# Attention loop: a third buffer for the transposed probabilities in the gain region, value products and output copies issued in pairs, and a later load of the second FFN gain row

A Trainium2 kernel in raw Bass, reviewed for correctness before it was run.

## The reference

~~~python
import jax, jax.numpy as jnp
from jax import lax
import numpy as np
D_MODEL = 1024
BATCH = 1
SEQ = 1024
DEPTH = 2
N_A_LAYERS = DEPTH // 2
N_B_LAYERS = DEPTH - N_A_LAYERS
POOL_WINDOWS = (2, 4, 8, 16)
N_POOL_GROUPS = len(POOL_WINDOWS)
POOL_GROUP = D_MODEL // N_POOL_GROUPS
HEAD_DIM = 64
N_HEADS = D_MODEL // HEAD_DIM
N_KV_HEADS = 4
GQA_GROUP = N_HEADS // N_KV_HEADS
WINDOW = 128
BLOCK = 128
ROPE_THETA = 10000.0
D_FF = ((8 * D_MODEL + 3 * 256 - 1) // (3 * 256)) * 256
PLE_DIM = 256
RMS_EPS = 1e-6
NEG_INF = -1e30
kernel_name = "yoco_pool_swa_sink_hybrid"
def rms_norm(x, g):
    xf = x.astype(jnp.float32)
    y = xf * lax.rsqrt(jnp.mean(xf * xf, axis=-1, keepdims=True) + RMS_EPS)
    return (y * g.astype(jnp.float32)).astype(x.dtype)
def rope_tables(seq):
    inv = 1.0 / (ROPE_THETA ** (jnp.arange(0, HEAD_DIM, 2, dtype=jnp.float32) / HEAD_DIM))
    ang = jnp.arange(seq, dtype=jnp.float32)[:, None] * inv[None, :]
    return jnp.cos(ang), jnp.sin(ang)
def apply_rope(x, cos, sin):
    xf = x.astype(jnp.float32)
    half = HEAD_DIM // 2
    x1, x2 = xf[..., :half], xf[..., half:]
    c = cos[None, :, None, :]
    s = sin[None, :, None, :]
    return jnp.concatenate([x1 * c - x2 * s, x2 * c + x1 * s], axis=-1).astype(x.dtype)
def multiscale_pool(x, w_pool, pool_scale):
    b, s, _ = x.shape
    xf = x.astype(jnp.float32).reshape(b, s, N_POOL_GROUPS, POOL_GROUP)
    cs = jnp.cumsum(xf, axis=1)
    t = jnp.arange(s)
    pooled = []
    for g, w in enumerate(POOL_WINDOWS):
        csg = cs[:, :, g]
        lower = jnp.concatenate([jnp.zeros((b, w, POOL_GROUP), jnp.float32), csg[:, :s - w]], axis=1)
        cnt = jnp.minimum(t + 1, w).astype(jnp.float32)[None, :, None]
        pooled.append((csg - lower) / cnt - xf[:, :, g])
    pooled = jnp.stack(pooled, axis=2).astype(x.dtype)
    y = jnp.einsum('bsgc,gcd->bsgd', pooled, w_pool).reshape(b, s, D_MODEL)
    return y * pool_scale
def sliding_window_sink_attention(q, k, v, sinks):
    b, s = q.shape[0], q.shape[1]
    nb = s // BLOCK
    qb = q.reshape(b, nb, BLOCK, N_KV_HEADS, GQA_GROUP, HEAD_DIM)
    def band(t):
        tb = t.reshape(b, nb, BLOCK, N_KV_HEADS, HEAD_DIM)
        prev = jnp.concatenate([jnp.zeros_like(tb[:, :1]), tb[:, :-1]], axis=1)
        return jnp.concatenate([prev, tb], axis=2)
    kb, vb = band(k), band(v)
    scores = jnp.einsum('bnqkgd,bnskd->bnkgqs', qb, kb).astype(jnp.float32) * (HEAD_DIM ** -0.5)
    blk = jnp.arange(nb)[:, None, None] * BLOCK
    qpos = blk + jnp.arange(BLOCK)[None, :, None]
    kpos = blk - BLOCK + jnp.arange(2 * BLOCK)[None, None, :]
    diff = qpos - kpos
    valid = (diff >= 0) & (diff < WINDOW) & (kpos >= 0)
    scores = jnp.where(valid[None, :, None, None], scores, NEG_INF)
    sink = sinks.astype(jnp.float32).reshape(N_KV_HEADS, GQA_GROUP)[None, None, :, :, None, None]
    sink = jnp.broadcast_to(sink, scores.shape[:-1] + (1,))
    probs = jax.nn.softmax(jnp.concatenate([scores, sink], axis=-1), axis=-1)[..., :-1]
    out = jnp.einsum('bnkgqs,bnskd->bnqkgd', probs.astype(v.dtype), vb)
    return out.reshape(b, s, N_HEADS * HEAD_DIM)
def swiglu(x, w_gate, w_up, w_down):
    return (jax.nn.silu(x @ w_gate) * (x @ w_up)) @ w_down
def setup_inputs(seed: int = 0) -> dict:
    key = jax.random.key(seed)
    ks = jax.random.split(key, 20)
    f32 = jnp.float32
    def nrm(k, shape, fan_in):
        return jax.random.normal(k, shape, f32) * (fan_in ** -0.5)
    def gain(k, shape):
        return 1.0 + 0.05 * jax.random.normal(k, shape, f32)
    return {
        "x": jax.random.normal(ks[0], (BATCH, SEQ, D_MODEL), f32),
        "p": jax.random.normal(ks[1], (DEPTH, BATCH, SEQ, PLE_DIM), f32),
        "mix_pre_g": gain(ks[2], (DEPTH, D_MODEL)),
        "mix_post_g": gain(ks[3], (DEPTH, D_MODEL)),
        "ffn_pre_g": gain(ks[4], (DEPTH, D_MODEL)),
        "ffn_post_g": gain(ks[5], (DEPTH, D_MODEL)),
        "pool_w": nrm(ks[6], (N_A_LAYERS, N_POOL_GROUPS, POOL_GROUP, POOL_GROUP), POOL_GROUP),
        "pool_scale": 1.0 + 0.1 * jax.random.normal(ks[7], (N_A_LAYERS, D_MODEL), f32),
        "kv_norm_g": gain(ks[8], (D_MODEL,)),
        "w_k": nrm(ks[9], (D_MODEL, N_KV_HEADS * HEAD_DIM), D_MODEL),
        "w_v": nrm(ks[10], (D_MODEL, N_KV_HEADS * HEAD_DIM), D_MODEL),
        "w_q": nrm(ks[11], (N_B_LAYERS, D_MODEL, N_HEADS * HEAD_DIM), D_MODEL),
        "w_o": nrm(ks[12], (N_B_LAYERS, N_HEADS * HEAD_DIM, D_MODEL), N_HEADS * HEAD_DIM),
        "sinks": 0.5 * jax.random.normal(ks[13], (N_B_LAYERS, N_HEADS), f32),
        "w_ff_gate": nrm(ks[14], (DEPTH, D_MODEL, D_FF), D_MODEL),
        "w_ff_up": nrm(ks[15], (DEPTH, D_MODEL, D_FF), D_MODEL),
        "w_ff_down": nrm(ks[16], (DEPTH, D_FF, D_MODEL), D_FF),
        "ple_norm_g": gain(ks[17], (DEPTH, D_MODEL)),
        "w_ple_gate": nrm(ks[18], (DEPTH, D_MODEL, D_MODEL), D_MODEL),
        "w_ple_proj": nrm(ks[19], (DEPTH, PLE_DIM, D_MODEL), PLE_DIM),
    }
def reference(x, p, mix_pre_g, mix_post_g, ffn_pre_g, ffn_post_g, pool_w, pool_scale,
              kv_norm_g, w_k, w_v, w_q, w_o, sinks, w_ff_gate, w_ff_up, w_ff_down,
              ple_norm_g, w_ple_gate, w_ple_proj):
    b, s, _ = x.shape
    cos, sin = rope_tables(s)
    h = x
    k_shared = None
    v_shared = None
    for i in range(DEPTH):
        hn = rms_norm(h, mix_pre_g[i])
        if i < N_A_LAYERS:
            m = multiscale_pool(hn, pool_w[i], pool_scale[i])
        else:
            j = i - N_A_LAYERS
            q = apply_rope((hn @ w_q[j]).reshape(b, s, N_HEADS, HEAD_DIM), cos, sin)
            m = sliding_window_sink_attention(q, k_shared, v_shared, sinks[j]) @ w_o[j]
        h = h + rms_norm(m, mix_post_g[i])
        f = swiglu(rms_norm(h, ffn_pre_g[i]), w_ff_gate[i], w_ff_up[i], w_ff_down[i])
        h = h + rms_norm(f, ffn_post_g[i])
        gate = jax.nn.sigmoid(rms_norm(h, ple_norm_g[i]) @ w_ple_gate[i])
        h = h + (p[i] @ w_ple_proj[i]) * gate
        if i == N_A_LAYERS - 1:
            hk = rms_norm(h, kv_norm_g)
            k_shared = apply_rope((hk @ w_k).reshape(b, s, N_KV_HEADS, HEAD_DIM), cos, sin)
            v_shared = (hk @ w_v).reshape(b, s, N_KV_HEADS, HEAD_DIM)
    return h
_drawn_inputs = setup_inputs
def setup_inputs(seed=0):
    import zlib
    import numpy as np
    out = dict(_drawn_inputs(seed))
    spreads = {}
    factors = {'sinks': 8.0, 'ple_norm_g': 6.444}
    for name, (base, spread) in spreads.items():
        noise = np.random.default_rng([zlib.crc32(name.encode()), seed]).standard_normal(out[name].shape)
        drawn = base * np.exp(spread * noise) if base else spread * noise
        out[name] = __import__('jax').numpy.asarray(drawn.astype(out[name].dtype))
    for name, factor in factors.items():
        out[name] = (out[name] * factor).astype(out[name].dtype)
    return out
~~~

## The kernel before

This version passed the check below.

Parts that the change does not touch are left out, as marked.

~~~python
from contextlib import ExitStack
import numpy as np
import concourse.bass as bass
from concourse import mybir
P = 128
F32 = mybir.dt.float32
F32R = mybir.dt.float32r
BF16 = mybir.dt.bfloat16
ALU = mybir.AluOpType
ACT = mybir.ActivationFunctionType
AX = mybir.AxisListType
D = 1024
SEQ = 1024
TILES = SEQ // P
PAIRS = TILES // 2
KD = D // P
HALF = 512
HEAD = 64
HEADS = D // HEAD
KV_HEADS = 4
GQA = HEADS // KV_HEADS
WINDOWS = (2, 4, 8, 16)
LONGEST = max(WINDOWS)
D_FF = 2816
GROUP = 256
GROUPS = D_FF // GROUP
PLE = 256
EPS = 1e-6
NEG = -2.0 ** 103
SLOTS = 6
ORDER = ("A11", "S3", "S2", "A12", "S1", "A22", "S4")
ORDER_FIRST = ("A11", "A12", "S3", "S2", "S1", "A22", "S4")
ORDER_LAST = ("A11", "S3", "S2", "A12", "A22", "S1", "S4")
# ... lines 34 to 58 left out
def trunk(nc, I, out):
    ctx = ExitStack()
    with ctx:
        credited = []
        def sem(name):
            return ctx.enter_context(nc.semaphore(name))
# ... lines 65 to 83 left out
        def sb(name, shape, dt=F32):
            return ctx.enter_context(nc.sbuf_tensor(name, shape, dt))
        def region(name, elements, *uses):
            views = {}
            for use in uses:
                with ExitStack() as inner:
                    for n, shape, dt in use:
                        views[n] = inner.enter_context(nc.sbuf_tensor(n, shape, dt))
            sb(name, [P, elements])
            return views
        H = sb("H", [P, TILES * D])
        ident = sb("ident", [P, P])
        small = sb("small", [P, 64])
        sinks = sb("sinks_row", [P, HEADS])
        def weights(name, shape):
            return [(name + "_hi", shape, F32R), (name + "_lo", shape, F32R)]
        KIB = 256
        placed_at = []
        def at(kib, *tensors):
            placed_at.append(kib)
            return ([(f"below_{len(placed_at)}", [P, kib * KIB], F32)] if kib else []) + list(tensors)
        PIECES = [P, 4, 4, P]
        FORM = [P, 4, P]
        GAIN_VIEWS = region("gain_or_late_activations", D, [("gain", [P, D], F32)], [("act_late", [P, 2, HALF], F32)])
        gain, ACT_LATE = GAIN_VIEWS["gain"], GAIN_VIEWS["act_late"]
        Z = region("Z", 186 * KIB,
                   at(0, *[(f"raw{i}", [P, D], F32) for i in range(SLOTS)], ("xn0", [P, D], F32), ("xn1", [P, D], F32),
                      ("tmp", [P, D], F32)),
                   at(0, ("b11_hi", PIECES, F32R), ("b11_lo", PIECES, F32R), ("t3_lo", PIECES, F32R)),
                   at(16, ("t3_raw", PIECES, F32)),
                   at(24, ("a11_hi", FORM, F32R), ("a11_lo", FORM, F32R), ("a12_hi", FORM, F32R), ("a12_lo", FORM, F32R),
                      ("m7", [P, HALF], F32), ("d_s4_hi", [P, 2 * P], F32R), ("d_s4_lo", [P, 2 * P], F32R),
                      ("t1_hi", PIECES, F32R), ("t2_hi", PIECES, F32R), ("t3_hi", PIECES, F32R), ("t4_hi", PIECES, F32R),
                      ("wd_hi", [P, 7, HALF], F32R), ("wd_lo", [P, 7, HALF], F32R), ("d_ab_hi", [P, 4, 2 * P], F32R),
                      ("b21_hi", PIECES, F32R), ("b21_lo", PIECES, F32R), ("b22_hi", PIECES, F32R), ("b22_lo", PIECES, F32R),
                      ("t1_lo", PIECES, F32R), ("t4_lo", PIECES, F32R), ("t2_lo", PIECES, F32R),
                      ("s2_hi", FORM, F32R), ("s2_lo", FORM, F32R), ("a22_hi", FORM, F32R), ("a22_lo", FORM, F32R),
                      ("s1_hi", FORM, F32R), ("s1_lo", FORM, F32R), ("s3_hi", FORM, F32R), ("s3_lo", FORM, F32R),
                      ("d_ab_lo", [P, 4, 2 * P], F32R), ("d_ac_hi", [P, 2, 2 * P], F32R), ("d_ac_lo", [P, 2, 2 * P], F32R),
                      ("s4_hi", FORM, F32R), ("s4_lo", FORM, F32R), ("a21_raw", FORM, F32)),
                   at(184, *[(n, [P, HEADS], F32) for n in ("sums", "sink_exp", "sinks_placed", "recip", "sums_placed")]),
                   at(26, ("a11_raw", FORM, F32)), at(30, ("a12_raw", FORM, F32)), at(35, ("d_s4_raw", [P, 2 * P], F32)),
                   at(82, ("wd_raw", [P, 7, HALF], F32)), at(158, ("s2_raw", FORM, F32)), at(162, ("a22_raw", FORM, F32)),
                   at(166, ("s1_raw", FORM, F32)), at(170, ("s3_raw", FORM, F32)), at(172, ("d_ab_raw", [P, 4, 2 * P], F32)),
                   at(178, ("d_ac_raw", [P, 2, 2 * P], F32)), at(182, ("s4_raw", FORM, F32)),
                   at(62, ("e_s4_hi", [P, 2 * P], F32R), ("e_s4_lo", [P, 2 * P], F32R), ("e_ac_hi", [P, 2, 2 * P], F32R),
                      ("e_ac_lo", [P, 2, 2 * P], F32R)),
                   at(63, ("e_s4_raw", [P, 2 * P], F32)), at(66, ("e_ac_raw", [P, 2, 2 * P], F32)),
                   at(24, ("up0_last", [P, HALF], F32)),
                   at(156, ("e_ab_hi", [P, 4, 2 * P], F32R), ("e_ab_lo", [P, 4, 2 * P], F32R)),
                   at(160, ("e_ab_raw", [P, 4, 2 * P], F32)),
# ... lines 135 to 155 left out
                   at(164, *[(f"probs{g}", [P, D], F32) for g in range(KV_HEADS)]),
                   at(180, ("post_gain", [P, D], F32)), at(92, ("ple_sig", [P, 2, HALF], F32)),
                   at(180, ("k_rot", [P, KV_HEADS, 2, HEAD], F32), ("rope_a", [P, 256], F32), ("rope_b", [P, 256], F32)),
                   at(180, ("pt1", [P, KD, P], F32)))
        A = B = DD = E = Z
        raw = [Z[f"raw{i}"] for i in range(SLOTS)]
        pool_raw, pool_xn = [Z["pool_raw0"], Z["pool_raw1"]], [Z["pool_xn0"], Z["pool_xn1"]]
        xn, tmp = [Z["xn0"], Z["xn1"]], Z["tmp"]
        xt_hi, xt_lo = [DD["xt0_hi"], DD["xt1_hi"]], [DD["xt0_lo"], DD["xt1_lo"]]
        post_gain = E["post_gain"]
# ... lines 166 to 179 left out
        ps = ctx.enter_context(nc.psum_tensor("ps", [P, 8, HALF], F32))
        def banks(b, n=2):
            return ps[:, b:b + n, :].rearrange("p b c -> p (b c)")
        spill = nc.dram_tensor("residual_spill", (2, P, TILES * D), F32, kind="Internal").ap()
        turned_spill = [nc.dram_tensor(f"turned_{x}_spill", (TILES, P, D), F32, kind="Internal").ap() for x in ("hi", "lo")]
# ... lines 185 to 187 left out
        def quarter(w, j):
            return w.rearrange("(k p) n -> p k n", p=P)[:, 4 * j:4 * j + 4, :]
        BASE, n = {}, 0
        for name, count in (("ple0", 10), ("kv", 4), ("mask", 1), ("q", 8), ("o", 8), ("ple1", 10)):
            BASE[name] = n
            n += count
        raw_loaded = [sem(f"raw_loaded{i}") for i in range(SLOTS)]
        pool_raw_loaded = [sem(f"pool_raw_loaded{j}") for j in range(2)]
        pool_w_hi, pool_w_ready = sem("pool_weight_hi_done"), sem("pool_weights_ready")
        hi_done = sem("weight_hi_done")
        w_ready = sem("weights_ready")
        def loaded(base, j, g=0):
            return raw_loaded[(base + j) % SLOTS], 16 * ((base + j) // SLOTS + 1 + g)
# ... lines 201 to 205 left out
        def load_unit(sp, base, j, src, g=0):
            if not isinstance(g, int) or base + j + 6 * g >= SLOTS:
                sp.wait_ge(w_ready, base + j + 6 * g - SLOTS + 1)
            slot = raw[(base + j) % SLOTS]
            sp.dma_start(shape_of(src, slot), src).then_inc(loaded(base, j)[0], 16)
# ... lines 211 to 214 left out
        def cut_lo(dve, base, j, dst_hi, dst_lo, g=0):
            dve.wait_ge(hi_done, base + j + 6 * g + 1)
            dve.tensor_tensor(dst_lo, shape_of(dst_lo, raw[(base + j) % SLOTS]), dst_hi.bitcast(F32),
                              ALU.subtract).then_inc(w_ready, 1)
        def cut_hi_scaled(act, base, j, dst, columns):
            s, value = loaded(base, j)
# ... lines 221 to 226 left out
        def cut_lo_scaled(dve, base, j, dst_hi, dst_lo, columns):
            dve.wait_ge(hi_done, base + j + 1)
            width = D // len(columns)
            for n, scale in enumerate(columns):
                last = dve.scalar_tensor_tensor(out=dst_lo[:, n, :], in0=raw[(base + j) % SLOTS][:, n * width:(n + 1) * width],
                                                scalar=scale, in1=dst_hi[:, n, :].bitcast(F32), op0=ALU.mult,
                                                op1=ALU.subtract)
            last.then_inc(w_ready, 1)
        def product(pe, out_, lhs, rhs, first, last):
            pe.matmul(out_, lhs[0], rhs[0], start=first, stop=False)
# ... lines 237 to 246 left out
        TURN = ("xn", "turned", "hi", "lo")
        MEAN = ("ssum", "mean", "rstd")
        POST = ("ssum2", "mean2", "rstd2", "scaled", "added")
        EMBED = ("p_hi", "p_lo")
        S = {}
# ... lines 252 to 270 left out
        def inv_rms(pool, s, i, p, sums_, mean_, rstd_, names=("ssum", "mean", "rstd")):
# ... lines 272 to 274 left out
            pool.tensor_tensor(rstd_, mean_, minus_half, ALU.pow).then_inc(s[names[2]][p], 1)
        def normed(dve, s, i, p, row=gain, xn=xn):
            dve.wait_ge(s["rstd"][p], s.done("rstd", i))
            dve.scalar_tensor_tensor(out=xn[p][:, :], in0=H[:, tile(i, p)], scalar=rstd[p], in1=row[:, :],
# ... lines 279 to 351 left out
        FN = {e: sem_c(f"ffn_norm_{e}") for e in ("ssum", "mean", "rstd", "xn", "turned", "hi", "lo", "raw")}
# ... lines 353 to 448 left out
        def column_load(eng, name, src):
            n = ("kv", "q").index(name)
            eng.dma_start(gain[:, 8 * n:8 * n + 8], src.rearrange("(k p) -> p k", p=P), allow_slow_non_contiguous=True).then_inc(gain_loaded, 16)
        GAIN = {"ffn0": 1, "ple0": 2, "kv": 3, "q": 4, "ffn1": 5, "ple1": 6}
        POSTG = {"pool": 1, "ffn0": 2, "o": 3, "ffn1": 4}
# ... lines 454 to 488 left out
        W = {n: (Z[f"{n.lower()}_hi"], Z[f"{n.lower()}_lo"]) for n in ORDER}
        X = {"A11": xb["b11"], "S3": xb["t3"], "S2": xb["t2"], "A12": xb["b21"], "S1": xb["t1"], "A22": xb["t4"],
             "S4": xb["b22"]}
        W_RAW = {n: Z[f"{n.lower()}_raw"] for n in ORDER + ("A21",)}
        m7, up0_last, act_late = Z["m7"], Z["up0_last"], ACT_LATE
        QUARTER = 2 * P
# ... lines 495 to 500 left out
        DA, DA_LAST = act_forms("d"), act_forms("e")
        wd_hi, wd_lo, wd_raw = Z["wd_hi"], Z["wd_lo"], Z["wd_raw"]
        DB = {"A11": 0, "S3": 1, "A12": 2, "S4": 3, "S1": 4, "S2": 5, "A22": 6}
        DOWN = (("S3", 0, 7), ("A11", 0, 4), ("A11", 1, 3), ("S3", 1, 6), ("A12", 0, 4), ("S2", 0, 5), ("A12", 1, 3),
                ("S2", 1, 7), ("S1", 0, 5), ("A22", 0, 6), ("S1", 1, 7), ("S4", 0, 5), ("A22", 1, 3), ("S4", 1, 7))
        ADDS = (("S3", 0, 1, 0), ("S3", 0, 1, 1), ("S3", 1, 1, 0), ("S3", 1, 1, 1), ("A12", 0, 0, 0), ("A12", 1, 0, 0),
                ("S1", 0, 1, 1), ("A22", 0, 1, 0), ("S1", 1, 1, 1), ("S4", 0, 0, 1), ("A22", 1, 1, 0), ("S4", 1, 0, 1))
        F = {
# ... lines 509 to 524 left out
        PRODUCTS, SUMMED = len(DOWN), len(ADDS)
        SUMS = ("S3", "S1", "S2", "S4")
# ... lines 527 to 695 left out
        D_COPIED = (("A12", 0), ("A12", 1), ("S1", 0), ("S1", 1))
# ... lines 697 to 709 left out
        def d_his(act, L, g, h, batches=range(4)):
# ... lines 711 to 713 left out
            for b in batches:
# ... lines 715 to 722 left out
                if b == 2 and h == 1:
                    act.activation(ab[0][:, 2, :], ab[1][:, 2, :], ACT.Copy)
                    act.activation(ab[0][:, 3, :], act_late[:, 1, QUARTER:], ACT.Copy).then_inc(F["d_hi"], 1)
                if b == 3:
                    act.activation(s4[0][:, :], s4[1][:, :], ACT.Copy).then_inc(F["d_hi"], 1)
# ... lines 728 to 887 left out
        def up_second_half(dve, L, g, t):
# ... lines 889 to 892 left out
            if not isinstance(g, int) or g > 0:
                dve.wait_ge(F["d_form"], 4 * (half_of(L, g, 0) - L))
            dve.tensor_tensor(act_late[:, t, :], ps[:, 1, :], m7[:, :], ALU.add).then_inc(F["up1"], 1)
        def up_first_half(dve, L, g, t):
            dve.wait_ge(F["product"], nth("A22", L, g, t))
# ... lines 898 to 1089 left out
        G = {
# ... lines 1091 to 1095 left out
        def ple_pe(pe, L, i, p):
# ... lines 1097 to 1102 left out
            if first_tile:
                for k in range(KD):
                    pe.wait_ge(w_ready, BASE[f"ple{L}"] + k + 1)
                    for c in range(2):
                        last = gate(c, k)
# ... lines 1108 to 1120 left out
            pe.wait_ge(s["p_lo"][p], s.done("p_lo", i))
            pe.wait_ge(w_ready, BASE[f"ple{L}"] + 10)
            for c in range(2):
                pe.wait_ge(g["prod"][c], free(t))
# ... lines 1125 to 1134 left out
        def ple_dve(dve, L, i, p):
            g, s, t = G, S[f"ple{L}"], TILES * L + 2 * i + p
            dve.wait_ge(ple_added[L], 1 + 2 * (2 * i + p))
            for c in range(2):
# ... lines 1139 to 1141 left out
                else:
                    dve.wait_ge(s["used"][p], s.done("used", i))
                dve.tensor_tensor(tmp[:, c * HALF:(c + 1) * HALF], ps[:, 6 + c, :], ple_sig[:, c, :],
                                  ALU.mult).then_inc(g["prod"][c], 1)
            for c in range(2):
                dve.wait_ge(g["prod"][c], done(t))
                dst = H[:, bass.ds((2 * i + p) * D + c * HALF, HALF)]
                dve.tensor_tensor(dst, dst, tmp[:, c * HALF:(c + 1) * HALF], ALU.add).then_inc(ple_added[L], 1)
        def p_load(sp, L, i, p):
            s = S[f"ple{L}"]
# ... lines 1152 to 1231 left out
        def q_pe(pe, i, p, halves):
            t = 2 * i + p
            pe.wait_ge(turned_moved[p], moved(PAIRS + 1 + i))
            for c in halves:
# ... lines 1236 to 1239 left out
                for k in range(KD):
                    if isinstance(i, int) and i == 0 and p == 0:
                        pe.wait_ge(w_ready, BASE["q"] + k + 1)
                    last = product(pe, ps[:, 2 + 2 * p + c, :], [x[p][:, k, :] for x in (xt_hi, xt_lo)],
                                   [x[:, k, c * HALF:(c + 1) * HALF] for x in w_q], k == 0, k == KD - 1)
                last.then_inc(q_out[c] if c == 0 else s_q["used"][p], 1)
        def q_turn(pe, i, p):
# ... lines 1247 to 1253 left out
            for k in range(KD):
                last = pe.transpose(banks(6)[:, k * P:(k + 1) * P], tmp[:, k * P:(k + 1) * P], ident[:, :])
            last.then_inc(q_turned, 1)
        def q_act(act, i, p):
            t = 2 * i + p
            act.wait_ge(q_turned, done(t))
            act.activation(qo[:, bass.ds(t, 1), :].rearrange("p a b -> p (a b)"), banks(6), ACT.Copy).then_inc(q_copied, 1)
        def q_dve(dve, i, p, halves):
            t = 2 * i + p
            for c in halves:
                if c == 0:
                    dve.wait_ge(q_out[0], done(t))
                    if isinstance(i, int) and i == 0 and p == 0:
                        dve.wait_ge(s_kv["rotated"][1], s_kv.done("rotated", PAIRS - 1))
                    dve.wait_ge(q_turned, free(t))
                    dve.wait_ge(q_rot[1], free(t))
                else:
                    dve.wait_ge(s_q["used"][p], s_q.done("used", i))
                    dve.wait_ge(q_rot[0], done(t))
                h8 = ps[:, 2 + 2 * p + c, :].rearrange("p (h d) -> p h d", d=HEAD)
                o8 = tmp[:, c * HALF:(c + 1) * HALF].rearrange("p (h d) -> p h d", d=HEAD)
                ta, tb = [x[:, :].rearrange("p (h d) -> p h d", d=32) for x in (rope_a, rope_b)]
                same = lambda x: x
                rope(dve, 5 * TILES + (2 * t + c) * 5, h8[:, :, 0:32], h8[:, :, 32:64], table("cos", i, p, 8),
                     table("sin", i, p, 8), (o8[:, :, 0:32], same), (o8[:, :, 32:64], same), ta, tb, q_rot[c])
        STEPS_A = TILES * KV_HEADS
        probs = [DD[f"probs{g}"] for g in range(KV_HEADS)]
        pt = [tmp[:, :].rearrange("p (k c) -> p k c", k=KD), E["pt1"]]
        mask = B["mask"]
        neg_sinks_set = sem("neg_sinks_set")
        at_scores, at_neg_max, at_gap = [sem(f"att_{x}") for x in ("scores", "neg_max", "sink_gap")]
        at_probs, at_sum, at_recip, at_normed = [sem(f"att_{x}") for x in ("probs", "sum", "recip", "normed")]
        at_turned, at_pv, at_out = [sem(f"att_{x}") for x in ("p_turned", "pv", "out")]
        at_pt_even, at_pt_odd = [sem(f"att_pt_{x}") for x in ("even", "odd")]
        def scores(pe, n):
            t, g, par = n // 4, n % 4, n % 2
            if g == 0:
                pe.wait_ge(q_copied, 1 + t + 1)
            if n >= 2:
                pe.wait_ge(at_probs, n - 1)
            for m in range(GQA):
                half = slice(HEAD * (m % 2), HEAD * (m % 2 + 1))
                k = GQA // 2 * g + m // 2
                last = pe.matmul(ps[:, 2 * par + m % 2, (m // 2) * 256:(m // 2 + 1) * 256].rearrange("p (b c) -> p b c", b=2),
                                 qo[half, t, k * P:(k + 1) * P], kT[half, t:t + 2, g, :], start=True, stop=True)
            last.then_inc(at_scores, 1)
        def softmax_max(dve, n):
            t, g, par = n // 4, n % 4, n % 2
            gs = slice(GQA * g, GQA * (g + 1))
# ... lines 1303 to 1324 left out
            gs = slice(GQA * (n % 4), GQA * (n % 4 + 1))
            dve.wait_ge(at_probs, n + 1)
            dve.tensor_tensor(placed[:, gs], sums[:, gs], sink_exp[:, gs], ALU.add).then_inc(at_sum, 1)
            dve.wait_ge(at_sum, n + 1)
            dve.reciprocal(recip[:, gs], placed[:, gs]).then_inc(at_recip, 1)
        def softmax_norm(pool, n):
            g = n % 4
            gs = slice(GQA * g, GQA * (g + 1))
            by_head = probs[g][:, :].rearrange("p (h k) -> p h k", h=GQA)
            pool.wait_ge(at_recip, n + 1)
            pool.tensor_tensor(by_head, by_head, recip[:, gs].unsqueeze(2).to_broadcast([P, GQA, 2 * P]), ALU.mult
                               ).then_inc(at_normed, 1)
        def turn_probs(pe, n):
            pe.wait_ge(at_normed, n + 1)
            for k in range(8):
                if n >= 1 and k % 4 == 0:
                    pe.wait_ge((at_pt_even, at_pt_odd)[k // 4], n)
                last = pe.transpose(banks(4)[:, k * P:(k + 1) * P], probs[n % 4][:, k * P:(k + 1) * P], ident[:, :])
            last.then_inc(at_turned, 1)
        def probs_copy_even(dve, n):
            dve.wait_ge(at_turned, n + 1)
            if n >= 2:
                dve.wait_ge(at_pv, n - 1)
            dve.tensor_copy(pt[n % 2][:, 0:4, :].rearrange("p a b -> p (a b)"), ps[:, 4, :]).then_inc(at_pt_even, 1)
        def probs_copy_odd(act, n):
            act.wait_ge(at_turned, n + 1)
            if n >= 2:
                act.wait_ge(at_pv, n - 1)
            act.activation(pt[n % 2][:, 4:8, :].rearrange("p a b -> p (a b)"), ps[:, 5, :], ACT.Copy).then_inc(at_pt_odd, 1)
        def values(pe, n):
            t, g = n // 4, n % 4
            pe.wait_ge(at_pt_even, n + 1)
            pe.wait_ge(at_pt_odd, n + 1)
            if n == 0:
                pe.wait_ge(q_copied, 1 + TILES)
            if n >= 2:
                pe.wait_ge(at_out, n - 1)
            by_block = pt[n % 2].rearrange("p (m b) c -> p m b c", b=2)
            for b in range(2):
                for r in range(2):
                    last = pe.matmul(ps[HEAD * r:HEAD * (r + 1), 6 + g % 2, (g // 2) * 256:(g // 2 + 1) * 256
                                        ].rearrange("p (m c) -> p m c", m=2),
                                     V[:, t + b, g * HEAD:(g + 1) * HEAD], by_block[:, 2 * r:2 * r + 2, b, :],
                                     start=(b == 0), stop=(b == 1))
            last.then_inc(at_pv, 1)
        def att_out(act, n):
            t, g = n // 4, n % 4
            act.wait_ge(at_pv, n + 1)
            act.activation(qo[:, t, g * 256:(g + 1) * 256], ps[:, 6 + g % 2, (g // 2) * 256:(g // 2 + 1) * 256], ACT.Copy
                           ).then_inc(at_out, 1)
        w_o = (A["w_o_hi"], A["w_o_lo"])
        s_o = S["o"]
        EARLY = 2
        def o_hi(act, i, p):
            if isinstance(i, int) and i == 0:
                act.wait_ge(at_turned, STEPS_A)
            act.wait_ge(at_out, 8 * i + 4 * p + 4)
            act.wait_ge(s_o["used"][p], s_o.free("used", i))
            act.activation(xt_hi[p][:, :, :].rearrange("p k c -> p (k c)"),
# ... lines 1384 to 1399 left out
        def o_product(pe, x, p, c, k):
            return product(pe, ps[:, 2 + 2 * p + c, :], [y[:, k, :] for y in x],
                           [y[:, k, c * HALF:(c + 1) * HALF] for y in w_o], k == 0, k == KD - 1)
        def o_pe_first(pe, blocks):
            for k in blocks:
                if k == 0:
                    pe.wait_ge(s_o["lo"][0], s_o.done("lo", 0))
                    pe.wait_ge(at_probs, STEPS_A)
                pe.wait_ge(w_ready, BASE["o"] + k + 1)
                for c in range(2):
                    last = o_product(pe, o_first, 0, c, k)
# ... lines 1411 to 1425 left out
        def _(sp):
# ... lines 1427 to 1478 left out
            def ple_loads(L):
                base, last = BASE[f"ple{L}"], (GROUPS - 1, 1)
                def load_back(j):
                    sp.dma_start(Z[f"back{j}"][:, :], spill[L][:, j * D:(j + 1) * D]).then_inc(F["back"][j], 16)
# ... lines 1483 to 1504 left out
            for j in range(4):
                load_unit(sp, BASE["kv"], j, quarter(I["w_k"] if j < 2 else I["w_v"], j % 2))
            load_unit(sp, BASE["mask"], 0, I["mask_unit"])
            def turned_out(t):
                i, p = t // 2, t % 2
# ... lines 1510 to 1561 left out
        def _(pool):
# ... lines 1563 to 1601 left out
            staggered(pool, [(2, rms("kv"))], head=False)
            for n in range(STEPS_A):
                softmax_norm(pool, n)
                if n == STEPS_A // 2:
                    o_first_hi(pool)
                if n == STEPS_A // 2 + 2:
                    o_first_lo(pool)
            staggered(pool, [(0, first_sums(1)), (-1, fn(1)), (0, rms_post("o"))], head=False, tail=False)
# ... lines 1610 to 1612 left out
        def _(act):
            def gain_row(name, src):
                row_load(act, gain, src, gain_loaded)
            act.dma_start(B["pool_gain"][:, 0:KD], I["mix_pre_g"][0].rearrange("(k p) -> p k", p=P),
                          allow_slow_non_contiguous=True).then_inc(pool_gain_loaded, 16)
# ... lines 1618 to 1620 left out
            def pool_cut(i, p):
# ... lines 1622 to 1625 left out
                row_load(act, post_gain, I["mix_post_g"][0], post_gain_loaded)
                gain_row("ffn0", I["ffn_pre_g"][0])
            pool_square_sum(act, 0, 0)
            staggered(act, [(1, lambda i, p: slot_hi(act, s, i, p)), (2, lambda i, p: pool_normed(act, i, p)),
# ... lines 1630 to 1635 left out
            def ffn(L):
# ... lines 1637 to 1645 left out
                def gate_cut(k):
                    cut_hi(act, BASE[f"ple{L}"], k, w_pg[0][:, k, :])
                def tile_squares(p):
                    act.wait_ge(post_added[L], 1 + p + 1)
# ... lines 1650 to 1663 left out
                act.wait_ge(F["late_form"], 4 * (L + 1))
                gain_row(f"ple{L}", I["ple_norm_g"][L])
                tile_squares(0)
                for j in range(2):
# ... lines 1668 to 1681 left out
                for k in range(2):
                    cut_hi(act, BASE[f"ple{L}"], KD + k, w_pp[0][:, k, :])
                p_hi(act, L, 0, 0)
            def ple(L):
# ... lines 1686 to 1689 left out
                def cuts(i, p):
                    if L == 0 and isinstance(i, int) and i == PAIRS - 1:
                        for j in (2 * p, 2 * p + 1):
                            if j == 0:
                                act.wait_ge(gain_loaded, 16 * GAIN["q"])
                            cut_hi_scaled(act, BASE["kv"], j, kv_dst(j)[0], kv_columns(j))
                staggered(act, [(1, lambda i, p: slot_hi(act, s, i, p)), (1, lambda i, p: p_hi(act, L, i, p)),
                                (2, lambda i, p: square_sum(act, s, i, p, ready)),
# ... lines 1698 to 1701 left out
                for par in range(2):
                    act.wait_ge(S["ple0"]["xn"][par], S["ple0"].done("xn", PAIRS - 1))
                column_load(act, "kv", I["kv_norm_g"])
                column_load(act, "q", I["mix_pre_g"][1])
            def ready(act, i, p):
                act.wait_ge(ple_added[0], 3 + 2 * (2 * i + p))
            def q_cut(i, p):
                if isinstance(i, int) and i == 0 and p == 0:
                    cut_hi(act, BASE["mask"], 0, mask[:, 0, :], columns=slice(0, 2 * P))
                if isinstance(i, int):
                    for k in (2 * (i // 3 * 2 + p), 2 * (i // 3 * 2 + p) + 1):
                        cut_hi_scaled(act, BASE["q"], k, w_q[0][:, k:k + 1, :], gain_columns["q"][k:k + 1])
            kv_parts = [(1, lambda i, p: kv_hi(act, i, p)), (2, at_first(both_gains)),
                        (2, lambda i, p: square_sum(act, s_kv, i, p, ready)),
                        (0, q_cut), (-1, lambda i, p: kv_act(act, i, p))]
            q_parts = [(0, at_last(lambda i, p: softmax_exp(act, 0))),
                       (-1, lambda i, p: q_act(act, i, p))]
            ffn(0)
            ple(0)
            staggered(act, kv_parts, after=q_parts, head=False, tail=False)
            staggered(act, q_parts, before=kv_parts, head=False, tail=False)
            act.wait_ge(w_ready, BASE["q"] + KD)
            gain_row("ffn1", I["ffn_pre_g"][1])
            def o_cut_hi(k):
                cut_hi(act, BASE["o"], k, w_o[0][:, k, :])
            softmax_exp(act, 1)
            act.wait_ge(s_q["used"][1], s_q.done("used", PAIRS - 1))
            for k in range(EARLY):
                o_cut_hi(k)
            q_act(act, PAIRS - 1, 1)
            for n in range(STEPS_A):
                if n + 2 < STEPS_A:
                    softmax_exp(act, n + 2)
                if n == STEPS_A - 1:
                    o_cut_hi(EARLY)
                if n >= 2:
                    att_out(act, n - 2)
                probs_copy_odd(act, n)
            for n in range(STEPS_A - 2, STEPS_A):
                att_out(act, n)
            def o_cuts(i, p):
                for k in range(EARLY + 1, KD):
                    o_cut_hi(k)
            def o_gain(i, p):
                act.wait_ge(at_pv, STEPS_A)
                row_load(act, post_gain, I["mix_post_g"][1], post_gain_loaded)
            staggered(act, [(0, at_first(o_gain)), (0, at_first(o_cuts)), (1, not_first(lambda i, p: o_hi(act, i, p))),
                            (-2, lambda i, p: fn_raw(act, 1, i, p)), (-1, lambda i, p: fn_squares(act, 1, i, p)),
                            (0, at_last(lambda i, p: first_hi(act, 1))),
                            (0, lambda i, p: output_squares(act, s_o, i, p)), (-2, lambda i, p: fn_hi(act, 1, i, p)),
                            (0, first_forms(1))],
                      tail=False, unrolled=True)
            ffn(1)
            ple(1)
        @block.vector
        def _(dve):
            def first_forms(L):
                return at_tile(TILES - 3, lambda i, p: [form_lo(dve, n, L, 0, 0) for n in ("A11", "A12")])
            def fn_parts(L):
                return lambda i, p: fn_lo(dve, L, i, p) if 2 * i + p >= 4 else None
            def fn_late_parts(L):
                return lambda i, p: fn_fourth_form(dve, L, 2 * i + p) if 2 * i + p >= 4 else fn_lo(dve, L, i, p)
            s = s_pool
            def pool_cut(i, p):
                dve.wait_ge(pool_gain_loaded, 16)
                for j in range(2):
                    dve.wait_ge(pool_raw_loaded[j], (32, 16)[j])
                    for k in range(4):
# ... lines 1770 to 1788 left out
            def ffn(L):
# ... lines 1790 to 1804 left out
                def gate_cut(k):
                    cut_lo(dve, BASE[f"ple{L}"], k, *[w[:, k, :] for w in w_pg])
                def between(k):
                    if k == 3:
# ... lines 1809 to 1827 left out
                for k in range(2):
                    cut_lo(dve, BASE[f"ple{L}"], KD + k, *[w[:, k, :] for w in w_pp])
                p_lo(dve, L, 0, 0)
            def ple(L):
                s = S[f"ple{L}"]
                def cuts(i, p):
                    if L == 0 and isinstance(i, int) and i == PAIRS - 1:
                        for j in (2 * p, 2 * p + 1):
                            if j == 0:
                                dve.wait_ge(gain_loaded, 16 * GAIN["q"])
                            cut_lo_scaled(dve, BASE["kv"], j, *kv_dst(j), kv_columns(j))
                def third_tile(i, p):
                    if 2 * i + p == 2:
# ... lines 1841 to 1846 left out
            def q_cut(i, p):
                if isinstance(i, int) and i == 0 and p == 0:
                    dve.wait_ge(hi_done, BASE["mask"] + 1)
                    dve.tensor_copy(mask[:, 1, :], raw[BASE["mask"] % SLOTS][:, 2 * P:4 * P]).then_inc(w_ready, 1)
                if isinstance(i, int):
                    for k in (2 * (i // 3 * 2 + p), 2 * (i // 3 * 2 + p) + 1):
                        cut_lo_scaled(dve, BASE["q"], k, *[w[:, k:k + 1, :] for w in w_q], gain_columns["q"][k:k + 1])
            def tables_ready(i, p):
                dve.wait_ge(consts_loaded, 16 * 3)
                dve.wait_ge(kv_zeroed, 2)
            def first_maximum(i, p):
# ... lines 1858 to 1862 left out
                dve.wait_ge(neg_sinks_set, 2)
                dve.wait_ge(hi_done, BASE["mask"] + 1)
                softmax_max(dve, 0)
            def second_maximum(i, p):
# ... lines 1867 to 1878 left out
            def o_cut_lo(k):
                cut_lo(dve, BASE["o"], k, *[w[:, k, :] for w in w_o])
            def o_cuts(i, p):
                for k in range(EARLY + 1, KD):
                    o_cut_lo(k)
            softmax_max(dve, 2)
            for n in range(STEPS_A):
                if n + 1 < STEPS_A:
                    softmax_recip(dve, n + 1)
                if n + 3 < STEPS_A:
                    softmax_max(dve, n + 3)
                probs_copy_even(dve, n)
                if n + 3 >= STEPS_A:
                    o_cut_lo(n + 3 - STEPS_A)
            def rows_ready(i, p):
                dve.wait_ge(post_gain_loaded, 16 * POSTG["o"])
                dve.wait_ge(gain_loaded, 16 * GAIN["ffn1"])
            staggered(dve, [(0, at_first(o_cuts)), (1, not_first(lambda i, p: o_lo(dve, i, p))),
                            (-1, at_first(rows_ready)), (-1, lambda i, p: add_post(dve, s_o, i, p)),
# ... lines 1898 to 1902 left out
        def _(pe):
# ... lines 1904 to 1936 left out
            kv_parts = [(1, turned(s_kv)), (0, lambda i, p: kv_pe(pe, i, p)), (-1, lambda i, p: kv_turn(pe, i, p))]
            def first_scores(i, p):
                pe.wait_ge(s_kv["lo"][1], s_kv.done("lo", PAIRS - 1))
                scores(pe, 0)
            q_parts = [(0, at_last(first_scores)), (0, lambda i, p: q_pe(pe, i, p, [0])),
                       (-1, lambda i, p: q_turn(pe, i, p)), (0, at_last(lambda i, p: scores(pe, 1))),
                       (0, lambda i, p: q_pe(pe, i, p, [1]))]
            staggered(pe, ple_parts[0], after=kv_parts, head=False, unrolled=True)
            pe.wait_ge(w_ready, BASE["kv"] + 4)
            staggered(pe, kv_parts, after=q_parts, head=False, tail=False)
            staggered(pe, q_parts, before=kv_parts, head=False, tail=False)
            pe.wait_ge(v_copied, TILES)
            scores(pe, 2)
            q_turn(pe, PAIRS - 1, 1)
            scores(pe, 3)
            for n in range(STEPS_A):
                if n == STEPS_A - 1:
                    o_pe_first(pe, range(EARLY))
                turn_probs(pe, n)
                if n + 4 < STEPS_A:
                    scores(pe, n + 4)
                if n >= 1:
                    values(pe, n - 1)
            values(pe, STEPS_A - 1)
            staggered(pe, [(0, lambda i, p: o_pe(pe, i, p))], head=False, tail=False, unrolled=True)
            ffn(1)
            staggered(pe, ple_parts[1], head=False, unrolled=True)
_INS = ["x", "mix_pre_g", "mix_post_g", "ffn_pre_g", "ffn_post_g", "pool_w", "pool_scale", "kv_norm_g", "w_k", "w_v",
        "w_q", "w_o", "sinks", "w_ff_gate", "w_ff_up", "w_ff_down", "ple_norm_g", "w_ple_gate", "w_ple_proj"]
def kernel(**inputs):
    import numpy as _np
    import concourse.bacc as _bacc
    from concourse import mybir as _mybir
    from concourse.bass_utils import run_bass_kernel_spmd as _run
    nc = _bacc.Bacc("TRN2", target_bir_lowering=False, num_devices=1, dynamic_dma_scratch_size=1024)
    arrays = {name: _np.ascontiguousarray(inputs[name]) for name in _INS}
    p = inputs["p"]
    arrays["pT"] = _np.ascontiguousarray(_np.asarray(p).reshape(p.shape[0], SEQ, PLE).transpose(0, 2, 1))
    arrays.update(constants())
    I = {}
    for name, a in arrays.items():
        I[name] = nc.dram_tensor(f"in_{name}", a.shape, _mybir.dt.from_np(a.dtype), kind="ExternalInput").ap()
    out = nc.dram_tensor("out_0", (1, SEQ, D), F32, kind="ExternalOutput").ap()
    trunk(nc, I, out)
# ... lines 1981 to 1983 left out
~~~

## The change

The transposed probabilities now rotate through three buffers instead of two. The third, `pt2`, takes the 4 KiB of the `gain` row, which is idle during attention. With the extra slot the tensor engine issues `values` two steps at a time on odd steps, and the scalar engine issues `att_out` two at a time on even steps, so each engine changes task less often. The `ffn1` gain row, formerly loaded before attention, is now loaded after the last value product.

~~~diff
--- before.py
+++ after.py
@@ -103,9 +103,10 @@
             placed_at.append(kib)
             return ([(f"below_{len(placed_at)}", [P, kib * KIB], F32)] if kib else []) + list(tensors)
         PIECES = [P, 4, 4, P]
         FORM = [P, 4, P]
-        GAIN_VIEWS = region("gain_or_late_activations", D, [("gain", [P, D], F32)], [("act_late", [P, 2, HALF], F32)])
+        GAIN_VIEWS = region("gain_or_late_activations", D, [("gain", [P, D], F32)], [("act_late", [P, 2, HALF], F32)],
+                            [("pt2", [P, KD, P], F32)])
         gain, ACT_LATE = GAIN_VIEWS["gain"], GAIN_VIEWS["act_late"]
         Z = region("Z", 186 * KIB,
                    at(0, *[(f"raw{i}", [P, D], F32) for i in range(SLOTS)], ("xn0", [P, D], F32), ("xn1", [P, D], F32),
                       ("tmp", [P, D], F32)),
@@ -1277,9 +1278,9 @@
                 rope(dve, 5 * TILES + (2 * t + c) * 5, h8[:, :, 0:32], h8[:, :, 32:64], table("cos", i, p, 8),
                      table("sin", i, p, 8), (o8[:, :, 0:32], same), (o8[:, :, 32:64], same), ta, tb, q_rot[c])
         STEPS_A = TILES * KV_HEADS
         probs = [DD[f"probs{g}"] for g in range(KV_HEADS)]
-        pt = [tmp[:, :].rearrange("p (k c) -> p k c", k=KD), E["pt1"]]
+        pt = [tmp[:, :].rearrange("p (k c) -> p k c", k=KD), E["pt1"], GAIN_VIEWS["pt2"]]
         mask = B["mask"]
         neg_sinks_set = sem("neg_sinks_set")
         at_scores, at_neg_max, at_gap = [sem(f"att_{x}") for x in ("scores", "neg_max", "sink_gap")]
         at_probs, at_sum, at_recip, at_normed = [sem(f"att_{x}") for x in ("probs", "sum", "recip", "normed")]
@@ -1342,25 +1343,25 @@
                 last = pe.transpose(banks(4)[:, k * P:(k + 1) * P], probs[n % 4][:, k * P:(k + 1) * P], ident[:, :])
             last.then_inc(at_turned, 1)
         def probs_copy_even(dve, n):
             dve.wait_ge(at_turned, n + 1)
-            if n >= 2:
-                dve.wait_ge(at_pv, n - 1)
-            dve.tensor_copy(pt[n % 2][:, 0:4, :].rearrange("p a b -> p (a b)"), ps[:, 4, :]).then_inc(at_pt_even, 1)
+            if n >= 3:
+                dve.wait_ge(at_pv, n - 2)
+            dve.tensor_copy(pt[n % 3][:, 0:4, :].rearrange("p a b -> p (a b)"), ps[:, 4, :]).then_inc(at_pt_even, 1)
         def probs_copy_odd(act, n):
             act.wait_ge(at_turned, n + 1)
-            if n >= 2:
-                act.wait_ge(at_pv, n - 1)
-            act.activation(pt[n % 2][:, 4:8, :].rearrange("p a b -> p (a b)"), ps[:, 5, :], ACT.Copy).then_inc(at_pt_odd, 1)
+            if n >= 3:
+                act.wait_ge(at_pv, n - 2)
+            act.activation(pt[n % 3][:, 4:8, :].rearrange("p a b -> p (a b)"), ps[:, 5, :], ACT.Copy).then_inc(at_pt_odd, 1)
         def values(pe, n):
             t, g = n // 4, n % 4
             pe.wait_ge(at_pt_even, n + 1)
             pe.wait_ge(at_pt_odd, n + 1)
             if n == 0:
                 pe.wait_ge(q_copied, 1 + TILES)
             if n >= 2:
                 pe.wait_ge(at_out, n - 1)
-            by_block = pt[n % 2].rearrange("p (m b) c -> p m b c", b=2)
+            by_block = pt[n % 3].rearrange("p (m b) c -> p m b c", b=2)
             for b in range(2):
                 for r in range(2):
                     last = pe.matmul(ps[HEAD * r:HEAD * (r + 1), 6 + g % 2, (g // 2) * 256:(g // 2 + 1) * 256
                                         ].rearrange("p (m c) -> p m c", m=2),
@@ -1719,10 +1720,8 @@
             ffn(0)
             ple(0)
             staggered(act, kv_parts, after=q_parts, head=False, tail=False)
             staggered(act, q_parts, before=kv_parts, head=False, tail=False)
-            act.wait_ge(w_ready, BASE["q"] + KD)
-            gain_row("ffn1", I["ffn_pre_g"][1])
             def o_cut_hi(k):
                 cut_hi(act, BASE["o"], k, w_o[0][:, k, :])
             softmax_exp(act, 1)
             act.wait_ge(s_q["used"][1], s_q.done("used", PAIRS - 1))
@@ -1733,19 +1732,21 @@
                 if n + 2 < STEPS_A:
                     softmax_exp(act, n + 2)
                 if n == STEPS_A - 1:
                     o_cut_hi(EARLY)
-                if n >= 2:
-                    att_out(act, n - 2)
+                if n % 2 == 0:
+                    for earlier in range(max(n - 3, 0), n - 1):
+                        att_out(act, earlier)
                 probs_copy_odd(act, n)
-            for n in range(STEPS_A - 2, STEPS_A):
+            for n in range(STEPS_A - 3, STEPS_A):
                 att_out(act, n)
             def o_cuts(i, p):
                 for k in range(EARLY + 1, KD):
                     o_cut_hi(k)
             def o_gain(i, p):
                 act.wait_ge(at_pv, STEPS_A)
                 row_load(act, post_gain, I["mix_post_g"][1], post_gain_loaded)
+                gain_row("ffn1", I["ffn_pre_g"][1])
             staggered(act, [(0, at_first(o_gain)), (0, at_first(o_cuts)), (1, not_first(lambda i, p: o_hi(act, i, p))),
                             (-2, lambda i, p: fn_raw(act, 1, i, p)), (-1, lambda i, p: fn_squares(act, 1, i, p)),
                             (0, at_last(lambda i, p: first_hi(act, 1))),
                             (0, lambda i, p: output_squares(act, s_o, i, p)), (-2, lambda i, p: fn_hi(act, 1, i, p)),
@@ -1954,10 +1955,11 @@
                     o_pe_first(pe, range(EARLY))
                 turn_probs(pe, n)
                 if n + 4 < STEPS_A:
                     scores(pe, n + 4)
-                if n >= 1:
-                    values(pe, n - 1)
+                if n % 2 == 1:
+                    for earlier in range(max(n - 2, 0), n):
+                        values(pe, earlier)
             values(pe, STEPS_A - 1)
             staggered(pe, [(0, lambda i, p: o_pe(pe, i, p))], head=False, tail=False, unrolled=True)
             ffn(1)
             staggered(pe, ple_parts[1], head=False, unrolled=True)
~~~

## The check

The check is the build for the chip, then a run in the instruction-level simulator with its race detector on. The run must end, and the outputs must be finite and agree with the reference within bounds. The ways it can end:

A. it passes
B. a data race: two accesses to the same memory (SBUF, PSUM or DRAM) that nothing orders, a PSUM bank conflict among them
C. a semaphore race: a wait that different increments can meet, or an increment or clear that is not ordered with a wait and can change what the wait sees
D. deadlock or hang: instructions wait on each other for ever, whether the build finds the cycle, the simulator stops, or the run times out
E. NaN or inf turns up in an output or on the way
F. wrong values: finite, but they differ from the reference by more than the check allows
G. a read of memory that was never written or still holds another tile's data, or an access out of bounds
H. the build refuses the kernel: no space, an operand or instruction that the hardware rules do not allow, or a check of the builder such as low-precision accumulation
I. the chip stops the program with an error

## The review, before the run

**Coverage of steps.**
- PE runs `values` for `range(max(n - 2, 0), n)` at odd n. That gives 0 at n=1, then 1,2 at n=3, and so on to 29,30 at n=31, with 31 after the loop.
- ACT runs `att_out` for `range(max(n - 3, 0), n - 1)` at even n. That gives nothing at n=0, 0 at n=2, 1,2 at n=4, and so on to 27,28 at n=30, with 29 to 31 in the tail.
- Both cover 0..31 once and in order, so `at_pv` and `at_out` still count steps.

**Buffer reuse.** `probs_copy_even` and `probs_copy_odd` at step n overwrite the slot that `values(n-3)` read. The wait `at_pv >= n - 2` is exactly the increment of `values(n-3)`. All three places index with `n % 3`.

**Deadlock, even step n on ACT.**
- `att_out(n-2)` needs `values(n-2)`, which is in PE step n-1 behind `turn_probs(n-1)` and `scores(n+3)`.
- `scores(n+3)` needs `softmax_exp(n+1)`, issued in ACT step n-1.
- `values(n-2)` needs `at_pt_odd >= n-1`, which is the copy in ACT step n-2. It also needs `at_out >= n-3`, which is `att_out(n-4)`, also in ACT step n-2.
- On DVE, `probs_copy_even(n)` needs `values(n-3)`. At n=6 that is `values(3)` in PE step 5, already ahead of `turn_probs(6)`.

**Deadlock, end of the loop.**
- `o_pe_first` at n=31 needs `o_cut_lo(1)` from DVE step 30. That step needs `at_pv >= 28`, met in PE step 29.
- `values(31)` needs `at_out >= 30`. `att_out(29)` follows `probs_copy_odd(31)` and needs `values(29)`, which is already issued.
- `o_first_hi` on Pool at n=16 is not shown. If it waits only for tile 0 (`at_out >= 4`), that is met early. With Pool held there, ACT can still reach an `at_out` of 15.

**PSUM.** `values(n)` writes bank 6 + n%2, and from n=2 on `at_out >= n-1` orders it after the last read of that bank. Within a pair the two banks differ. Banks 4 and 5 keep their `at_pt_even`/`at_pt_odd` waits in `turn_probs`.

**First write of `pt2` (n=2).** This place deserves the least trust, because no new wait protects it.
- The `kv` and `q` gain columns are elements 0..15, which DVE's half (0..511) overwrites.
- ACT's reads of them in `cut_hi_scaled` are over, since `cut_lo_scaled` waits on `hi_done`.
- DVE's own reads are closed through PE. The first `q_pe` waits `w_ready >= BASE["q"] + k + 1` for all k before incrementing `q_out[0]`, and `q_dve` waits for that.
- The column DMAs were waited for with `gain_loaded >= 16 * GAIN["q"]`.
- ACT's half (512..1023) last held the `ple0` row. ACT waited for `S["ple0"]["xn"]` on both parities before loading the columns.

**Removed `w_ready` wait on ACT.** It guarded the gain DMA, which has moved. The early `o_cut_hi` calls still follow the wait on `s_q["used"][1]`, which PE raises only after the same `w_ready` values.

**Moved gain load.** `o_gain` waits `at_pv >= STEPS_A`, so every read and write of `pt2` precedes the DMA. It is still the fifth load on `gain_loaded`, and `rows_ready` waits for 80 before the add and norm. No shown code waits for 80 earlier, so the delay closes no cycle. `act_late` is first used in the FFN, after that row.

**Weaker DVE knowledge near the end.** The `at_pv` wait ahead of `o_cut_lo(0..2)` drops by one at each step. This would matter only if `w_o_lo` lay over data that `values` still reads. The old waits did not cover the last value products either, so an overlay on data that those products read would have raced before.

**Shapes and initialisation.** `pt2` is 8 × 128 fp32 = 1024 elements, the size of the region, and a tensor view of the same kind as `pt1`. Both halves are written before `values` reads them. Arithmetic and accumulation order do not change, and no semaphore is added.

**Tail.** Steps 30 and 31 still use `tmp` and `pt1` (30%3=0, 31%3=1), so later reuse of those two buffers is ordered as before.

Chances: A 89%, B 4%, C 1%, D 2%, E 0.5%, F 1.5%, G 0.5%, H 1%, I 0.5%.

Forecast: A.

## The result

The version passed the check. It also gave the right result on a Trainium2 chip.

## An earlier try

An earlier version of this change failed with a data race:

~~~text
RaceCondition: Single-core race (core 0)
WRITE(o_first_hi) without proper synchronization with prior op WRITE(pt2) which is Activation instruction #805, but this WRITE is only synchronized with Activation instructions through #802.
Prior Instruction I-2724 : ACT Activation wait:S[att_pv]>=12 out=[dt.float32@pt2_set+512:[[1024, 128], [1, 512]]] in=[dt.float32@ps_set+2560:[[4096, 128], [1, 512]], 0, 1, 0] func=ActivationFunctionType.Copy  update:S[att_pt_odd]++1
Current Instruction I-1207 :  PL TensorCopy wait:S[att_out]>=4 out=[dt.float32r@o_first_hi_set:[[1024, 128], [1, 1024]]] in=[dt.float32@qo_set:[[8192, 128], [1, 1024]]]  update:S[hi0]++1
~~~

From that version to this one:

~~~diff
--- before.py
+++ after.py
@@ -98,19 +98,20 @@
         def weights(name, shape):
             return [(name + "_hi", shape, F32R), (name + "_lo", shape, F32R)]
         KIB = 256
         placed_at = []
         def at(kib, *tensors):
             placed_at.append(kib)
             return ([(f"below_{len(placed_at)}", [P, kib * KIB], F32)] if kib else []) + list(tensors)
         PIECES = [P, 4, 4, P]
         FORM = [P, 4, P]
-        GAIN_VIEWS = region("gain_or_late_activations", D, [("gain", [P, D], F32)], [("act_late", [P, 2, HALF], F32)])
+        GAIN_VIEWS = region("gain_or_late_activations", D, [("gain", [P, D], F32)], [("act_late", [P, 2, HALF], F32)],
+                            [("pt2", [P, KD, P], F32)])
         gain, ACT_LATE = GAIN_VIEWS["gain"], GAIN_VIEWS["act_late"]
         Z = region("Z", 186 * KIB,
                    at(0, *[(f"raw{i}", [P, D], F32) for i in range(SLOTS)], ("xn0", [P, D], F32), ("xn1", [P, D], F32),
                       ("tmp", [P, D], F32)),
                    at(0, ("b11_hi", PIECES, F32R), ("b11_lo", PIECES, F32R), ("t3_lo", PIECES, F32R)),
                    at(16, ("t3_raw", PIECES, F32)),
                    at(24, ("a11_hi", FORM, F32R), ("a11_lo", FORM, F32R), ("a12_hi", FORM, F32R), ("a12_lo", FORM, F32R),
                       ("m7", [P, HALF], F32), ("d_s4_hi", [P, 2 * P], F32R), ("d_s4_lo", [P, 2 * P], F32R),
                       ("t1_hi", PIECES, F32R), ("t2_hi", PIECES, F32R), ("t3_hi", PIECES, F32R), ("t4_hi", PIECES, F32R),
@@ -150,19 +151,19 @@
                    at(132, *weights("w_kv", [P, KD, 2 * GROUP])),
                    at(100, ("kT", [P, TILES + 1, KV_HEADS, P], F32), ("V", [P, TILES + 1, GROUP], F32),
                       ("mask", [P, 2, 2 * P], F32),
                       ("cos", [P, TILES, 32], F32), ("sin", [P, TILES, 32], F32)),
                    at(36, *weights("w_q", [P, KD, D])), at(36, *weights("w_o", [P, KD, D])),
                    at(132, ("qo", [P, TILES, D], F32)),
                    at(164, *[(f"probs{g}", [P, D], F32) for g in range(KV_HEADS)]),
                    at(180, ("post_gain", [P, D], F32)), at(92, ("ple_sig", [P, 2, HALF], F32)),
                    at(180, ("k_rot", [P, KV_HEADS, 2, HEAD], F32), ("rope_a", [P, 256], F32), ("rope_b", [P, 256], F32)),
-                   at(180, ("pt1", [P, KD, P], F32)), at(24, ("pt2", [P, KD, P], F32)))
+                   at(180, ("pt1", [P, KD, P], F32)))
         A = B = DD = E = Z
         raw = [Z[f"raw{i}"] for i in range(SLOTS)]
         pool_raw, pool_xn = [Z["pool_raw0"], Z["pool_raw1"]], [Z["pool_xn0"], Z["pool_xn1"]]
         xn, tmp = [Z["xn0"], Z["xn1"]], Z["tmp"]
         xt_hi, xt_lo = [DD["xt0_hi"], DD["xt1_hi"]], [DD["xt0_lo"], DD["xt1_lo"]]
         post_gain = E["post_gain"]
         kT, V = B["kT"], B["V"]
         qo = B["qo"]
         ssum, mean, rstd = [[small[:, 2 * n + p:2 * n + p + 1] for p in range(2)] for n in range(3)]
@@ -1272,19 +1273,19 @@
                     dve.wait_ge(q_rot[0], done(t))
                 h8 = ps[:, 2 + 2 * p + c, :].rearrange("p (h d) -> p h d", d=HEAD)
                 o8 = tmp[:, c * HALF:(c + 1) * HALF].rearrange("p (h d) -> p h d", d=HEAD)
                 ta, tb = [x[:, :].rearrange("p (h d) -> p h d", d=32) for x in (rope_a, rope_b)]
                 same = lambda x: x
                 rope(dve, 5 * TILES + (2 * t + c) * 5, h8[:, :, 0:32], h8[:, :, 32:64], table("cos", i, p, 8),
                      table("sin", i, p, 8), (o8[:, :, 0:32], same), (o8[:, :, 32:64], same), ta, tb, q_rot[c])
         STEPS_A = TILES * KV_HEADS
         probs = [DD[f"probs{g}"] for g in range(KV_HEADS)]
-        pt = [tmp[:, :].rearrange("p (k c) -> p k c", k=KD), E["pt1"], E["pt2"]]
+        pt = [tmp[:, :].rearrange("p (k c) -> p k c", k=KD), E["pt1"], GAIN_VIEWS["pt2"]]
         mask = B["mask"]
         neg_sinks_set = sem("neg_sinks_set")
         at_scores, at_neg_max, at_gap = [sem(f"att_{x}") for x in ("scores", "neg_max", "sink_gap")]
         at_probs, at_sum, at_recip, at_normed = [sem(f"att_{x}") for x in ("probs", "sum", "recip", "normed")]
         at_turned, at_pv, at_out = [sem(f"att_{x}") for x in ("p_turned", "pv", "out")]
         at_pt_even, at_pt_odd = [sem(f"att_pt_{x}") for x in ("even", "odd")]
         def scores(pe, n):
             t, g, par = n // 4, n % 4, n % 2
             if g == 0:
@@ -1714,20 +1715,18 @@
             kv_parts = [(1, lambda i, p: kv_hi(act, i, p)), (2, at_first(both_gains)),
                         (2, lambda i, p: square_sum(act, s_kv, i, p, ready)),
                         (0, q_cut), (-1, lambda i, p: kv_act(act, i, p))]
             q_parts = [(0, at_last(lambda i, p: softmax_exp(act, 0))),
                        (-1, lambda i, p: q_act(act, i, p))]
             ffn(0)
             ple(0)
             staggered(act, kv_parts, after=q_parts, head=False, tail=False)
             staggered(act, q_parts, before=kv_parts, head=False, tail=False)
-            act.wait_ge(w_ready, BASE["q"] + KD)
-            gain_row("ffn1", I["ffn_pre_g"][1])
             def o_cut_hi(k):
                 cut_hi(act, BASE["o"], k, w_o[0][:, k, :])
             softmax_exp(act, 1)
             act.wait_ge(s_q["used"][1], s_q.done("used", PAIRS - 1))
             for k in range(EARLY):
                 o_cut_hi(k)
             q_act(act, PAIRS - 1, 1)
             for n in range(STEPS_A):
                 if n + 2 < STEPS_A:
@@ -1740,18 +1739,19 @@
                 probs_copy_odd(act, n)
             for n in range(STEPS_A - 3, STEPS_A):
                 att_out(act, n)
             def o_cuts(i, p):
                 for k in range(EARLY + 1, KD):
                     o_cut_hi(k)
             def o_gain(i, p):
                 act.wait_ge(at_pv, STEPS_A)
                 row_load(act, post_gain, I["mix_post_g"][1], post_gain_loaded)
+                gain_row("ffn1", I["ffn_pre_g"][1])
             staggered(act, [(0, at_first(o_gain)), (0, at_first(o_cuts)), (1, not_first(lambda i, p: o_hi(act, i, p))),
                             (-2, lambda i, p: fn_raw(act, 1, i, p)), (-1, lambda i, p: fn_squares(act, 1, i, p)),
                             (0, at_last(lambda i, p: first_hi(act, 1))),
                             (0, lambda i, p: output_squares(act, s_o, i, p)), (-2, lambda i, p: fn_hi(act, 1, i, p)),
                             (0, first_forms(1))],
                       tail=False, unrolled=True)
             ffn(1)
             ple(1)
         @block.vector
~~~

## Which parts matter

Each of these was run through the same check:

- the change without its part at lines 1346 to 1362 (from `if n >= 2:`) of the kernel before: passed the check
- the change without its part at lines 1723 to 1724 (from `act.wait_ge(w_ready, BASE["q"] + KD)`) of the kernel before: failed with a data race ("RaceCondition: Single-core race (core 0) / WRITE(pt2) without proper synchronization with prior op WRITE(gain) that updates gain_loaded to 80, but this WRITE only waited on gain_loaded >= 64. The prior op is SDMA packets on HWDGE queue of Activation (qActDynamicHW) engines 0,1,2,3,4,5,6,7,8,9,10,11,12,13,14,15 (#7 on engine 0). / Prior Instruction I-2540 : ACT DMACopy wait:S[weights_ready]>=23 out=[dt.float32@gain_set:[[1024, 128], [1, 1024]]] in=[dt.float32@in_ffn_pre_g_set+1024:[[0, 128], [1, 1024]]] queue=qActDynamicHW mode=Copy oob_is_err=True cce_op")

## Why

**Where the third slot lives.** This is what the earlier try got wrong.
- There `pt2` sat in `Z`, declared `at(24, ("pt2", [P, KD, P], F32))`. The raw slots fill 0 to 24 KiB, so that is the place of `xn0`.
- The race detector named Pool's `WRITE(o_first_hi)` against ACT's `WRITE(pt2)`. The declaration of `o_first_hi` is left out, but the report shows that the two overlap.
- The ACT copy waits `S[att_pv]>=12`. With the wait `at_pv >= n - 2` this is n=14, and 14 % 3 = 2 selects `pt2`.
- Pool issues `o_first_hi` after `softmax_norm(16)`. The latest ACT work behind that is `softmax_exp(16)`, issued at the head of ACT step 14.
- After it in that step come `att_out(11)`, `att_out(12)` and the copy. That is three instructions, which agrees with #802 known and #805 not. The body of `softmax_exp` is partly left out, so this matching is an inference.
- The passing version puts `pt2` in `gain_or_late_activations`, a region separate from `Z`. Pool's early write then has nothing in common with it.

**First write of `pt2`, at n=2.** The new home brings its own earlier user, the gain row.
- With the two lines from `act.wait_ge(w_ready, BASE["q"] + KD)` kept, the check failed. `WRITE(pt2)` had only waited on `gain_loaded >= 64`, while the `ffn1` load raises it to 80.
- The reported DMA waits for 23, which is BASE["q"] = 10 + 4 + 1 = 15 plus KD = 8. It is the old early load.
- The 64 is the fourth load, `16 * GAIN["q"]`, so the `kv` and `q` columns are covered. With no wait on that load before the first write of `pt2`, keeping it is a race.

**The moved load.** `o_gain` issues it after `act.wait_ge(at_pv, STEPS_A)`, that is 32. The last user of `pt2` is step 29, so all its reads are over. DVE waits `16 * GAIN["ffn1"]` = 80 in `rows_ready`.

**Slot reuse.** The copies at step n overwrite the slot read by `values(n-3)`, whose increment makes `at_pv` equal to n-2. The wait is exactly that. PE also issues `values(n-3)` ahead of `turn_probs(n)`, in step n-1 at even n and in step n-2 at odd n, so the wait `at_turned >= n + 1` may already order the overwrite. A looser `at_pv` wait was not run. Keeping `n % 2` in `values` alone would read another step's slot (not run).

**Pairing.** In code order at odd n from 3 to 27, PE runs `turn_probs(n)`, `scores(n+4)`, `values(n-2)`, `values(n-1)`.
- `values(n-1)` waits for `at_out >= n - 2`, that is `att_out(n-3)`. ACT issues it at step n-1, before the copy that the same product also needs.
- If ACT at even n also issued `att_out(n-1)`, it would stand before `probs_copy_odd(n)`. PE holds `values(n-1)` in step n+1 behind `turn_probs(n+1)`, which waits for that copy. ACT would wait for PE and PE for ACT (not run).

**PSUM.** The two products of a pair use banks 6 and 7. From n=2 on, `at_out >= n - 1` orders each product after the last copy out of its bank.

**Which parts carry the result.** The change without the three-slot waits and indices passed. The pairing therefore passes the check with two slots as well, and the third slot is not needed for correctness.

**Not settled.** No run tests the slot wait one step looser, the pairing one step further ahead, or the load moved earlier within attention. No timings are shown, so the gain in speed is unknown.

## On a chip

The version gave the right result on a Trainium2 chip, as stated with the result. What a simulator pass leaves open in general is real engine timing: the Trainium skill's page "PSUM — Partial Sum Buffer" says that the chip does not arbitrate accesses to one bank and quadrant, so banks 4 to 7 rely wholly on the waits in the code.

## The review in hindsight

The forecast was right. The deciding step was naming the "First write of `pt2` (n=2)" as the least trusted place and closing it with the column loads at `gain_loaded >= 16 * GAIN["q"]`. The bound on the moved load, `at_pv >= STEPS_A`, closed the other end. The run that kept the early load failed at a write of `pt2`, and its message shows the 64 that the review relied on.

One step was thinner than the code allowed. `o_first_hi` was examined only for deadlock, though the earlier try shows that the danger was memory: Pool is not ordered behind ACT's copies there. The review placed `pt2` in the gain region but never said that this region is disjoint from everything Pool writes in `Z`.

The "Weaker DVE knowledge" item argued that an overlay "would have raced before". The placements stand in lines that the kernel before leaves out, and the diff of the earlier try now prints them: `w_o` starts at 36 KiB and takes two halves of 32 KiB, ending at 100 KiB. `tmp` ends at 36, `kT` starts at 100 with `V` behind it, and `pt1` is at 180, so nothing overlaps.

## What to carry to other kernels

When a buffer is added inside memory that other views share, list every view over those bytes and find, for its first write and its last read, what orders it against each of them, including an engine that starts the next phase early. A semaphore that proves one engine's older output is finished does not cover that engine's later instructions, as the report with #802 and #805 shows. A prefetch whose memory gains a new user before the prefetched data is read must move behind that user's last read, and its old issue must go.
